# A change to a kernel

A Trainium2 kernel in raw Bass. Each change is traced through the code before it is run; then its result is given, and at the end why.

## The inputs

From the reference program:

~~~python
D_MODEL = 1024
BATCH = 1
SEQ = 256
DEPTH = 2
HEAD_DIM = 64
N_MIXERS = 2
DSW_GROUPS = ((128, 1), (512, 4), (2048, 16))
DSW_N_GROUPS = len(DSW_GROUPS)
DSW_HEADS_PER_GROUP = D_MODEL // (2 * HEAD_DIM)
DSW_HEADS = DSW_N_GROUPS * DSW_HEADS_PER_GROUP
DSW_OUT_WIDTH = DSW_HEADS_PER_GROUP * HEAD_DIM
MOBA_HEADS = D_MODEL // HEAD_DIM
MOBA_BLOCK = 256
MOBA_TOPK = 3
MOBA_Q_CHUNK = 32
D_FF = 4 * D_MODEL
REL_BUCKETS = 32
REL_MAX_DISTANCE = 2048
BIAS_HEADS = max(DSW_HEADS, MOBA_HEADS)
N_A_LAYERS = (DEPTH + 1) // 2
N_B_LAYERS = DEPTH // 2
EPS = 1e-6
NEG = -1e30
SCALE = HEAD_DIM ** -0.5
CTX_LEN = 256
GRID_W = 64
ROPE_THETA = 10000.0
QBLK = 128
A_HEADS = (D_MODEL // 2) // HEAD_DIM
A_KV_HEADS = A_HEADS // 4
A_WIDTH = A_HEADS * HEAD_DIM
B_WIDTH = D_MODEL - A_WIDTH
CONV_WIDTH = 31
AB_IN = A_WIDTH + 2 * A_KV_HEADS * HEAD_DIM + 2 * B_WIDTH
C_HEADS = (D_MODEL // 2) // HEAD_DIM
C_KV_HEADS = C_HEADS // 4
C_WIDTH = C_HEADS * HEAD_DIM
WINDOW = 128
def setup_inputs(seed=0):
    out = dict(first_inputs(seed))
    for name, value in second_inputs(seed + 1).items():
        if name != "x":
            out[name + "_2"] = value
    return out
def setup_inputs(seed=0):
    import zlib
    import numpy as np
    out = dict(_drawn_inputs(seed))
    spreads = {}
    factors = {'norm_mix': 4.647,
     'norm_ffn': 3.232,
     'a_q_gain': 8.0,
     'a_k_gain': 8.0,
     'b_q_gain': 8.0,
     'b_k_gain': 8.0,
     'ctx_2': 3.723,
     'mod_b_2': 2.802,
     'ln1_g_2': 8.0,
     'ln2_g_2': 5.759,
     'q_norm_a_2': 8.0,
     'k_norm_a_2': 8.0,
     'conv_b_2': 8.0,
     'conv_ln_g_2': 8.0,
     'conv_ln_b_2': 8.0,
     'q_norm_c_2': 8.0,
     'k_norm_c_2': 22.826,
     'sink_c_2': 8.0,
     'pool_scale_2': 8.0,
     'rt_grp_b_2': 8.0,
     'rt_exp_b_2': 8.0}
    for name, (base, spread) in spreads.items():
        noise = np.random.default_rng([zlib.crc32(name.encode()), seed]).standard_normal(out[name].shape)
        drawn = base * np.exp(spread * noise) if base else spread * noise
        out[name] = jnp.asarray(drawn.astype(out[name].dtype))
    for name, factor in factors.items():
        out[name] = (out[name] * factor).astype(out[name].dtype)
    return out
~~~

## The kernel

This version passes the check below. Parts that the changes do not touch are left out, as marked.

~~~python
from contextlib import ExitStack
import numpy as np
import concourse.bass as bass
from concourse import mybir
def Record(**fields):
    return type("Record", (), fields)
F32, I32, U32 = mybir.dt.float32, mybir.dt.int32, mybir.dt.uint32
ALU, ACT, AX = mybir.AluOpType, mybir.ActivationFunctionType, mybir.AxisListType.X
P = 128
D = 1024
KD = D // P
SEQ = CTX = 256
# ... lines 13 to 16 left out
BANK = 512
# ... lines 18 to 30 left out
NE = EG * EPG
CAP = 64
# ... lines 33 to 37 left out
MID = 8
# ... lines 39 to 121 left out
    def tiles(self, n, trips=1):
# ... lines 123 to 140 left out
def build(nc, ins, out):
    ctx = ExitStack()
    with ctx:
# ... lines 144 to 151 left out
        def shared(kind, **totals):
            if kind not in kinds:
                kinds[kind] = (sems(kind, " ".join(totals)), {n: 0 for n in totals})
            sem_set, base = kinds[kind]
            before = Record(**base)
            for n, total in totals.items():
                base[n] += total
            return sem_set, before
# ... lines 160 to 171 left out
        modrow = sb("modrow", [P, BANK])
# ... lines 173 to 177 left out
        PS = ctx.enter_context(nc.psum_tensor("PS", [P, 8, BANK], F32))
# ... lines 179 to 202 left out
        rows_d = dram("rows_d", (SEQ + CTX, 4, D))
        mod_d = dram("mod_d", (2, 2, 6 * D))
        R = Ring()
# ... lines 206 to 209 left out
        for l in range(2):
            head = R.tiles(5)
            body = R.tiles(16)
            tail = R.tiles(7)
# ... lines 214 to 230 left out
        used = [sem(f"tile_used{s}") for s in range(RING)]
# ... lines 232 to 235 left out
        def tile_used(eng, tile, i=0):
            eng.wait_ge(used[tile.slot], use(tile, i) + 1)
# ... lines 238 to 270 left out
        def act_norm_sums(act, n, tiles=(0, 1)):
# ... lines 272 to 275 left out
        def act_norm_sum(act, n, t):
# ... lines 277 to 279 left out
            root(act, n.root[:, t:t + 1], n.total[:, t:t + 1], D).then_inc(n.s.root, 1)
# ... lines 281 to 298 left out
        def norm_out(eng, n, half):
            for k in range(4 * half, 4 * half + 4):
# ... lines 301 to 309 left out
                elif b is None:
                    eng.tensor_scalar(dst, src, g, None, ALU.mult).then_inc(n.s.out, 1)
                else:
                    eng.tensor_scalar(dst, src, g, b, ALU.mult, ALU.add).then_inc(n.s.out, 1)
# ... lines 314 to 399 left out
        def dve_qkv(dve, q, between=None):
            own = own_steps(dve)
            for u, w in enumerate(q.units):
# ... lines 403 to 418 left out
                if w.qk.rope is None:
                    for c in range(w.qk.dup):
                        ins = dve.tensor_tensor(dst[:, :, c, :], src, inv, ALU.mult)
# ... lines 422 to 436 left out
                for c in range(w.qk.dup):
                    ins = dve.tensor_tensor(dst[:, :, c, :], r[1], r[2], ALU.add)
# ... lines 439 to 537 left out
        def dve_pairs(dve, a, between=None):
# ... lines 539 to 555 left out
            def plain_tops(i):
# ... lines 557 to 559 left out
                dve.tensor_scalar(pair_col(3, i), pair_col(0, i), -SCALE, None, ALU.mult).then_inc(s.top, 1)
            for i in range(n + 2):
# ... lines 562 to 570 left out
                if i < n:
# ... lines 572 to 578 left out
                    for u in range(2):
                        p = a.probs(i, u)
                        dve.tensor_scalar(p, p, pair_col(2, i)[:, u:u + 1], None, ALU.mult).then_inc(s.normed, 1)
# ... lines 582 to 615 left out
        def dve_proj(dve, x, units=None):
            for u, w in enumerate(x.units):
# ... lines 618 to 622 left out
                if w.gate is not None:
                    dve.tensor_tensor(gated, src, w.gate, ALU.mult).then_inc(x.s.gated, 1)
# ... lines 625 to 636 left out
        def pe_ffn(pe, f, tail=None):
# ... lines 638 to 673 left out
            for j in range(1, FF_TILES - 3):
                first, mod_a, mod_b, second = T.body[4 * (j - 1):4 * j]
# ... lines 676 to 696 left out
        def act_ffn(act, f, tail=None):
# ... lines 698 to 711 left out
        def dve_ffn(dve, f, rows=None, tail=None):
            s, b0 = f.s, f.b
            def hidden_out(j):
                for b in range(2):
                    dve.wait_ge(s.relu, b0.relu + 2 * j + b + 1)
                    dve.tensor_tensor(hiddenT[:, j % 2, 2 * b:2 * b + 2, :].rearrange("p a b -> p (a b)"),
                                      relu[:, b, :], relu[:, b, :], ALU.mult).then_inc(s.hidden, 1)
            def mod_part(r, b, tile, i, ks):
                base = b0.mod_step + (2 * r + b) * MOD_STEPS
                for k in ks:
                    for v in range(2):
# ... lines 723 to 725 left out
                        else:
                            dve.wait_ge(s.mod_step, base + n - 1)
                            ins = dve.scalar_tensor_tensor(acc, w, silu_c[:, k, v:v + 1], acc, ALU.mult, ALU.add)
                        ins.then_inc(used[tile.slot] if n == MOD_STEPS else s.mod_step, 1)
            def mod_row(r):
# ... lines 731 to 734 left out
                dve.tensor_tensor(modrow[:, :], PS[:, 2 + r % 2, :], modbias[:, :], ALU.add).then_inc(s.mod_row, 1)
# ... lines 736 to 759 left out
        def pool_ffn(pool, f):
            s, b0 = f.s, f.b
            for r in range(MOD_N // 2):
                if r:
                    pool.wait_ge(s.mod_row, b0.mod_row + r)
                for b in range(2):
                    cols = slice((2 * r + b) * BANK, (2 * r + b + 1) * BANK)
                    pool.dma_start(modbias[64 * b:64 * b + 64, :],
                                   ins["mod_b_2"][f.l:f.l + 1, cols].to_broadcast([64, BANK])).then_inc(s.mod_bias, 16)
                pool.wait_ge(s.mod_row, b0.mod_row + r + 1)
                for b in range(2):
                    cols = slice((2 * r + b) * BANK, (2 * r + b + 1) * BANK)
                    pool.dma_start(mod_d[f.l, :, cols], modrow[64 * b:64 * b + 64:32, :]).then_inc(s.mod_out, 16)
# ... lines 773 to 859 left out
        def mid_used(eng, tile):
            if tile.slot is None:
                eng.wait_ge(tile.done, tile.done_at)
            else:
                tile_used(eng, tile)
        def pe_moe(pe, m):
# ... lines 866 to 895 left out
            def gate_up(u, gate, up, gate_done, up_done):
                xT = XgT[:, u, :].rearrange("p (k c) -> p k c", k=KD)
                gate, up = columns_of(gate), columns_of(up)
                for k in range(KD):
                    g = pe.matmul(PS[0:CAP, u, :], xT[:, k, :], gate[k], start=(k == 0), stop=(k == KD - 1))
                    if k == KD - 1:
                        g.then_inc(gate_done, 1) if gate_done is not None else None
# ... lines 903 to 910 left out
            def down(u, tile, done):
# ... lines 912 to 919 left out
            def inner(e, u, tiles, i=0):
                gate, up = tiles
# ... lines 922 to 925 left out
            def outer(e, u, dn, i=0):
                pe.wait_ge(s.hT, b0.hT + e + 1)
                pe.wait_ge(s.y_copied, b0.y_copied + e + 1)
# ... lines 929 to 949 left out
            def middle(e, M):
                for u, gate, up, dn in ((1, M.gate_a, M.up_a, M.down_a), (0, M.gate_b, M.up_b, M.down_b)):
                    pe.wait_ge(s.xT, b0.xT + e + 1)
                    mid_ready(pe, gate)
                    mid_ready(pe, up)
                    gate_up(u, gate, up, mid_done(gate), mid_done(up))
                    tokens_in(1 - u, MID + 1)
                    pe.wait_ge(s.hT, b0.hT + e)
                    pe.wait_ge(s.y_copied, b0.y_copied + e)
                    mid_ready(pe, dn)
                    down(1 - u, dn, mid_done(dn))
                    hidden_turned(e)
                    e += 1
            with pe.Fori(0, MID) as i:
                both(i, W.body)
            middle(2 * MID + 1, m.mid)
            with pe.Fori(MID + 1, NE // 2 - 1) as i:
# ... lines 967 to 971 left out
            inner(NE - 1, 1, W.tail[0:2])
            outer(NE - 2, 0, W.tail[2])
            hidden_turned(NE - 1)
            outer(NE - 1, 1, W.tail[3])
            o = m.o
            with pe.If(extra > 0):
                with pe.Fori(0, extra) as i:
                    gate, up, dn = m.T.over
                    pe.wait_ge(o.gathered, (i + 1) * 16)
                    turn_x(0, o.step)
                    pe.wait_ge(o.step, i * STEPS + X_OUT)
                    pe.wait_ge(o.full, (i + 1) * 32)
                    gate_up(0, gate, up, None, o.step)
                    pe.wait_ge(o.step, i * STEPS + HIDDEN)
                    turn_h(o.step)
                    pe.wait_ge(o.step, i * STEPS + H_OUT)
                    pe.wait_ge(o.down_full, (i + 1) * 16)
                    down(0, dn, o.down)
                    pe.wait_ge(o.step, i * STEPS + Y_COPIED)
        def combine_order(T):
            return (2, 3, 0, 1)[4 - T:] if T == 4 else (0, 1)
        def act_moe(act, m):
# ... lines 994 to 1001 left out
            act.wait_ge(s.group_top, b0.group_top + 1)
            for t in range(T):
                act.activation(m.gexp[:, t, :], m.logits[:, t, 0:EG], ACT.Exp, bias=m.ngtop[:, t:t + 1],
# ... lines 1005 to 1011 stand in the diff
            spare_load(act, m, "gate_b", 1)
            def x_out(u, done):
                act.copy(XgT[:, u, :], PS[:, 4 + u, :]).then_inc(done, 1)
            def swish_gate(u, done):
                act.activation(swish[CAP:P, :], PS[0:CAP, u, :], ACT.Silu).then_inc(done, 1)
            def y_out(u, done):
                act.copy(Yo[:, u, :], PS[:, 2 + u, :]).then_inc(done, 1)
            def gate_out(u, gate, i=0):
# ... lines 1020 to 1025 stand in the diff
                y_out(u, s.y_copied)
            W, last = m.T, NE // 2 - 1
            gate_out(0, W.head[0])
            gate_out(1, W.body[0])
            rows_out(0, W.body[2], first=True)
            gate_out(0, W.body[3])
            rows_out(1, W.body[5], first=True)
            def both(i, B):
                gate_out(1, B[0], i)
                rows_out(0, B[2], i)
                gate_out(0, B[3], i)
                rows_out(1, B[5], i)
            def middle(M):
# ... lines 1039 to 1047 stand in the diff
            with act.Fori(MID + 1, last) as i:
                both(i, W.rest)
# ... lines 1050 to 1056 stand in the diff
            o = m.o
            with act.If(extra > 0):
                with act.Fori(0, extra) as i:
                    act.wait_ge(o.step, i * STEPS + X_TURNED)
# ... lines 1061 to 1069 stand in the diff
            act.wait_ge(s.weights_ready, b0.weights_ready + 1)
            for n, t in enumerate(combine_order(T)):
                act.wait_ge(s.fetched[n], (b0.fetched0, b0.fetched2)[n // 2] + 16)
                act.activation(fetched[:, n, 0, :], fetched[:, n, 0, :], ACT.Copy, scale=m.wts[:, 0, t:t + 1])\
                   .then_inc(s.weighted, 1)
        def dve_moe(dve, m, first=None, after=None):
            s, b0, T, n = m.s, m.b, m.tiles, 2 * m.tiles
            step = own_steps(dve)
            def do(ins):
                step(ins)
                step.wait()
            def over(a, shape, *axes):
                for x in axes:
                    a = a.unsqueeze(x)
                return a.to_broadcast(shape)
            def flat(a):
                return a.rearrange("p a b -> p (a b)")
            dve.memset(Xg[0:CAP], 0.0).then_inc(s.cleared, 1)
            do(dve.memset(m.picked[:, T, :], 0.0))
            dve.wait_ge(s.logits, b0.logits + T // 2)
            dve.wait_ge(s.weights, b0.weights + 64)
            do(dve.tensor_tensor(m.logits, PS[:, 4, 0:T * (EG + NE)].rearrange("p (t e) -> p t e", t=T),
                                 over(m.rb, [P, T, EG + NE], 1), ALU.add))
            groups, shape = m.logits[:, :, 0:EG], [P, T, EG]
            do(dve.tensor_reduce(m.gtop, groups, AX, ALU.max))
            do(dve.tensor_tensor(m.gmark, groups, over(m.gtop, shape, 2), ALU.is_equal))
            do(dve.tensor_tensor(m.gmark, m.gmark, over(C("first"), shape, 1), ALU.mult))
            do(dve.tensor_reduce(m.gsel, m.gmark, AX, ALU.max))
            shape = [P, T, NE]
            do(dve.tensor_tensor(m.masked, over(C("group"), shape, 1), over(m.gsel, shape, 2), ALU.not_equal))
            do(dve.scalar_tensor_tensor(m.masked, m.masked, NEG, m.logits[:, :, EG:], ALU.mult, ALU.add))
            for t in range(T):
                do(dve.max(m.etop[:, t, :], m.masked[:, t, :]))
                do(dve.max_index(m.eidx[:, t, :], m.etop[:, t, :], m.masked[:, t, :]))
            do(dve.tensor_copy(m.esel, m.eidx[:, :, 0:2].rearrange("p t j -> p j t")))
            hot = m.hot.rearrange("p j t e -> p (j t) e")
            do(dve.tensor_tensor(hot, over(C("expert"), [P, n, NE], 1), over(flat(m.esel), [P, n, NE], 2),
                                 ALU.is_equal))
            dve.tensor_tensor(m.picked[:, 0:T, :], m.hot[:, 0], m.hot[:, 1], ALU.add).then_inc(s.picked, 1)
            dve.tensor_scalar(m.ngtop, m.gtop, -1.0, None, ALU.mult).then_inc(s.group_top, 1)
            dve.tensor_tensor(m.gap, m.etop[:, :, 1], m.etop[:, :, 0], ALU.subtract).then_inc(s.expert_gap, 1)
            code = [C("token")[:, 4 * j:4 * j + T] for j in range(2)]
            for j in range(2):
                do(dve.tensor_tensor(m.hot_token[:, j], m.hot[:, j], over(code[j], shape, 2), ALU.mult))
            dve.wait_ge(s.rank, b0.rank + 1)
            rank = PS[:, 5, 0:T * NE].rearrange("p (t e) -> p t e", t=T)
            for j in range(2):
                do(dve.tensor_tensor(m.tmp[:, j], m.hot[:, j], rank, ALU.mult))
            tmp, pos, turn = m.tmp.rearrange("p j t e -> p (j t) e"), flat(m.pos), flat(m.turn_no)
            do(dve.tensor_reduce(pos, tmp, AX, ALU.add))
            dve.tensor_tensor(m.slot_hot, over(C("slot"), [P, n, CAP], 1), over(pos, [P, n, CAP], 2),
                              ALU.is_equal).then_inc(s.placed, 1)
            full = T * P // CAP - 1
            do(dve.tensor_copy(m.count, PS[:, 5, T * NE:(T + 1) * NE]))
            do(dve.tensor_tensor(m.more[:, :, 0:full], over(m.count, [P, NE, full], 2),
                                 over(C("full")[:, 0:full], [P, NE, full], 1), ALU.is_gt))
            do(dve.tensor_reduce(m.extra, m.more[:, :, 0:full], AX, ALU.add))
            def rows_of(first, last, idx_done, row_done):
                dve.wait_ge(s.ids, b0.ids + 1 + 2 * (first > 0))
                idx_done(dve.tensor_scalar(m.idx[0:CAP, first:last], PS[0:CAP, 7, first:last], -0.25, PLACES / 4,
                                           ALU.mult, ALU.add))
                dve.wait_ge(s.ids, b0.ids + 2 + 2 * (first > 0))
                row_done(dve.tensor_scalar(m.row[:, first:last], PS[:, 7, first:last], -2.0, C("half"),
                                           ALU.mult, ALU.add))
            rows_of(0, NE, lambda ins: ins.then_inc(s.routed, 1), lambda ins: ins.then_inc(s.row_known, 1))
            def place_overflow():
                x = m.extra
                for i in range(5):
                    y, d = m.scan[i % 2], 1 << i
                    dve.tensor_copy(y[:, 0:d], x[:, 0:d])
                    do(dve.tensor_tensor(y[:, d:], x[:, d:], x[:, 0:NE - d], ALU.add))
                    x = y
                through = x
                do(dve.tensor_tensor(m.before, through, m.extra, ALU.subtract))
                start, blk, slot = flat(m.start), flat(m.blk), flat(m.slot)
                do(dve.tensor_tensor(tmp, hot, over(m.before, [P, n, NE], 1), ALU.mult))
                do(dve.tensor_reduce(start, tmp, AX, ALU.add))
                marks = m.more.rearrange("p a b -> p (a b)")[:, 0:n * full].rearrange("p (a b) -> p a b", b=full)
                do(dve.tensor_tensor(marks, over(pos, [P, n, full], 2), over(C("full")[:, 0:full], [P, n, full], 1),
                                     ALU.is_ge))
                do(dve.tensor_reduce(turn, marks, AX, ALU.add))
                do(dve.tensor_scalar(blk, turn, 0.0, -float(PLACES), ALU.is_equal, ALU.mult))
                do(dve.tensor_tensor(blk, blk, turn, ALU.add))
                do(dve.scalar_tensor_tensor(blk, start, -1.0, blk, ALU.add, ALU.add))
                do(dve.scalar_tensor_tensor(slot, turn, -float(CAP), pos, ALU.mult, ALU.add))
                do(dve.tensor_tensor(m.over_hot, over(C("block"), [P, n, OVER], 1), over(blk, [P, n, OVER], 2),
                                     ALU.is_equal))
                for j in range(2):
                    part = m.over_hot[:, j * T:(j + 1) * T, :]
                    do(dve.tensor_tensor(part, part, over(code[j], [P, T, OVER], 2), ALU.mult))
                dve.tensor_tensor(m.slot_hot, over(C("slot"), [P, n, CAP], 1), over(slot, [P, n, CAP], 2),
                                  ALU.is_equal).then_inc(s.placed, 1)
                r = slice(0, 1)
                do(dve.tensor_tensor(m.full_before[r], over(through[r], [1, OVER, NE], 1),
                                     C("over")[r].rearrange("p (b e) -> p b e", b=OVER), ALU.is_le))
                do(dve.tensor_reduce(m.regsf[r, 0:OVER], m.full_before[r], AX, ALU.add))
                do(dve.tensor_scalar(m.regsf[r, 0:OVER], m.regsf[r, 0:OVER], float(NE - 1), None, ALU.min))
                do(dve.tensor_copy(m.regsf[r, OVER:OVER + 1], through[r, NE - 1:NE]))
                dve.tensor_copy(m.regs[r], m.regsf[r]).then_inc(s.routed, 1)
            def weights():
                dve.wait_ge(s.expert_exp, b0.expert_exp + 1)
                dve.wait_ge(s.group_exp, b0.group_exp + T)
                do(dve.scalar_tensor_tensor(m.den, m.ratio, 1.0, m.gsum, ALU.add, ALU.mult))
                do(dve.reciprocal(m.wts[:, 0, :], m.den))
                do(dve.tensor_tensor(m.wts[:, 1, :], m.wts[:, 0, :], m.ratio, ALU.mult))
                dve.sem_inc(s.weights_ready, 1)
            def hidden(u, done):
                dve.tensor_tensor(hid[CAP:P, :], PS[CAP:P, u, :], swish[CAP:P, :], ALU.mult).then_inc(done, 1)
            def h_out(done):
                dve.tensor_copy(hidT.rearrange("p a b -> p (a b)"), PS[:, 6, 0:4 * CAP]).then_inc(done, 1)
            def tokens_out(e, u):
                dve.wait_ge(s.x_turned, b0.x_turned + e + 1)
                dve.tensor_copy(XgT[:, u, :], PS[:, 4 + u, :]).then_inc(s.xT, 1)
            def hidden_out(e, u, up, i=0):
                dve.wait_ge(s.swish, b0.swish + e + 1)
                tile_used(dve, up, i)
# ... lines 1186 to 1191 stand in the diff
            hidden_out(0, 0, m.T.head[1])
            weights()
# ... lines 1194 to 1210 stand in the diff
            with dve.Fori(MID + 1, NE // 2 - 1) as i:
                both(i, m.T.rest)
            rows_of(NE, NB, lambda ins: ins.then_inc(s.routed, 1), lambda ins: ins.then_inc(s.row_known, 1))
# ... lines 1214 to 1219 stand in the diff
                    dve.wait_ge(o.step, i * STEPS + SWISH)
                    dve.wait_ge(o.step, i * STEPS + GATE_UP)
# ... lines 1222 to 1236 stand in the diff
        def router_loads(pool, m):
            pool.dma_start(m.rw[:, :, 0:EG], ins["rt_grp_w_2"][m.l].rearrange("(k p) e -> p k e", p=P))\
                .then_inc(m.s.weights, 16)
            pool.dma_start(m.rw[:, :, EG:], ins["rt_exp_w_2"][m.l].rearrange("(k p) e -> p k e", p=P))\
                .then_inc(m.s.weights, 16)
            pool.dma_start(m.rb[:, 0:EG], ins["rt_grp_b_2"][m.l:m.l + 1, :].to_broadcast([P, EG]))\
                .then_inc(m.s.weights, 16)
            pool.dma_start(m.rb[:, EG:], ins["rt_exp_b_2"][m.l:m.l + 1, :].to_broadcast([P, NE]))\
                .then_inc(m.s.weights, 16)
        def pool_moe(pool, m, beside=None, gates_in=None):
# ... lines 1247 to 1250 left out
            def gather(u, blk, done):
                pool.indirect_dma_start(out=Xg[0:CAP, u, :], out_offset=None, in_=tokens_d,
                                        in_offset=bass.IndirectOffsetOnAxis(ap=m.idx[0:CAP, blk:blk + 1], axis=0),
                                        bounds_check=SEQ + CTX - 1, oob_is_err=False).then_inc(done, 16)
            def scatter(u, blk, done):
                pool.indirect_dma_start(out=half_rows,
                                        out_offset=bass.IndirectOffsetOnAxis(ap=m.row[:, blk:blk + 1], axis=0),
                                        in_=Yo[:, u, :], in_offset=None,
                                        bounds_check=8 * (SEQ + CTX) - 1, oob_is_err=False).then_inc(done, 16)
            half_rows = rows_d.rearrange("t j (h c) -> (t j h) c", h=2)
            pool.wait_ge(s.cleared, b0.cleared + 1)
            for e in range(NE + 4):
                if e < NE:
# ... lines 1264 to 1269 stand in the diff
                    pool.wait_ge(s.routed, b0.routed + 3)
                    extra = pool.value_load(m.regs[0:1, OVER:OVER + 1], min_val=0, max_val=m.over)
                    pool.wait_ge(s.x_turned, b0.x_turned + NE - 1)
                    with pool.If(extra > 0):
                        gather(0, NE, m.o.gathered)
                if e >= 4:
                    if e == 4:
# ... lines 1277 to 1283 stand in the diff
            pool.wait_ge(s.row_known, b0.row_known + 2)
            o = m.o
            def overflow_rows(i):
                with pool.If(extra > i):
                    if i:
                        gather(0, NE + i, o.gathered)
                    pool.wait_ge(o.step, i * STEPS + Y_COPIED)
                    scatter(0, NE + i, o.y_stored)
                    pool.wait_ge(o.y_stored, (i + 1) * 16)
                    if i + 1 < m.over:
                        overflow_rows(i + 1)
            overflow_rows(0)
            for u in range(2):
                pool.wait_ge(s.y_stored[u], b0.y_stored0 + NE // 2 * 16)
            pool.sem_inc(s.stored, 1)
# ... lines 1299 to 1304 stand in the diff
        kT2 = area(12288, 2, SEQ + CTX)
        v2 = area(13312, 4, P)
        W2 = 15872
        rope_bufs = dict(normed=area(W2, 3, BANK), squares=area(W2 + 1536, 2, BANK),
# ... lines 1309 to 1313 left out
        gates = area(10240, 2, D)
# ... lines 1315 to 1318 left out
            return modT[:, c:c + KD]
        def gain_of(l, j, which):
            c = ((l * 2 + j) * 2 + which) * KD
            return modg[:, c:c + KD]
# ... lines 1323 to 1329 stand in the diff
        L = second[0]
        L.nc = norm_stage(cx, XT[:, :, SEQ:SEQ + CTX], gain_of(0, 1, 0), shift_of(0, 1, 0),
                          [(s_cx, 16)] + mod_ready)
        L.nx = norm_stage(hx, XT[:, :, 0:SEQ], gain_of(0, 0, 0), shift_of(0, 0, 0), f_b.done + mod_ready)
# ... lines 1334 to 1345 left out
        L.qc = qkv_stage(XT, attention_units(Tq, Tk, (2, 3), (2, 3), "q_norm_a_2", "k_norm_a_2"), hold=True, **rope_bufs)
        L.q = qkv_stage(XT, attention_units(Tq, Tk, (0, 1), (0, 1), "q_norm_a_2", "k_norm_a_2"), **rope_bufs)
        def grouped_steps(tiles, out, keys_of, bias_of=None):
            steps = []
            for p in range(4):
                kv = p // 2
                for t in range(tiles):
                    k0, k1 = keys_of(t)
                    halves = [slice(u * HD, (u + 1) * HD) for u in range(2)]
                    steps.append(Record(
                        pair=p, width=k1 - k0, out=out[:, p, t * P:(t + 1) * P],
                        scores=[(u, 0, qT2[h, p, t * P:(t + 1) * P], kT2[h, kv, k0:k1]) for u, h in enumerate(halves)],
# ... lines 1358 to 1378 left out
        DIAGS = 2 * D // P
# ... lines 1380 to 1382 left out
        L.at = second_attention(grouped_steps(4, ot_ab, lambda t: (0, 512) if t < 2 else (SEQ, SEQ + CTX)),
                                L.qc.done + L.q.done + glu_done, 6, biased=False)
# ... lines 1385 to 1389 left out
        L.pr = proj_stage(lambda k: ot_ab[:, k, :] if k < 4 else MT[:, k, :], out_units(T_abo, (2, 3), (0, 1)),
                          L.at.done, temp=area(12288, 2, BANK))
        L.nc2 = norm_stage(cx, XT[:, :, SEQ:SEQ + CTX], gain_of(0, 1, 1), shift_of(0, 1, 1),
                           [(L.pr.s.added, L.pr.b.added + 4)])
        L.nx2 = norm_stage(hx, XT[:, :, 0:SEQ], gain_of(0, 0, 1), shift_of(0, 0, 1), L.pr.done)
        L = second[1]
        L.nc = norm_stage(cx, XT[:, :, SEQ:SEQ + CTX], gain_of(1, 1, 0), shift_of(1, 1, 0), [])
        L.nx = norm_stage(hx, XT[:, :, 0:SEQ], gain_of(1, 0, 0), shift_of(1, 0, 0), [], bank=4, col=8,
                          spare=area(12544, D))
# ... lines 1399 to 1401 left out
        L.q = qkv_stage(XT, units, **rope_bufs)
# ... lines 1403 to 1411 left out
        L.at = second_attention(
            grouped_steps(2, MT1, lambda t: (0, 512), lambda t: band[:, t:t + 1, :]),
            L.q.done + [(s_band.loaded, 16), (s_nsinks, 1)], 7,
            sinks=lambda p, u, sign: sinks[:, (1 - sign) // 2, 2 * p:2 * p + 2][:, u if isinstance(u, slice) else slice(u, u + 1)])
        L.pr = proj_stage(lambda k: MT1[:, k, :], out_units(T_cdo, (0, 1)), L.at.done + [(s_pool.out, 4)])
        L.nx2 = norm_stage(hx, XT[:, :, 0:SEQ], gain_of(1, 0, 1), shift_of(1, 0, 1), L.pr.done)
        Xg = area(4096, 2, D)
# ... lines 1419 to 1421 left out
        hidT = area(12288, 4, CAP)
        Yo = area(12544, 2, BANK)
        token_rows = area(6144, 2, D)
# ... lines 1425 to 1427 left out
        spare_pieces = (
            dict(down_a=[(area(0, 4, D), 0)],
                 gate_b=[(modacc[:, :, :], 0), (xn[:, :, :].rearrange("p a (b c) -> p (a b) c", c=BANK), 4)],
                 up_b=[(eighths(16576, 4), 0), (eighths(10240, 4), 4)]),
            dict(gate_a=[(eighths(8192, 4), 0), (eighths(15616, 4), 4)],
                 down_a=[(area(0, 4, D), 0)],
                 gate_b=[(modacc[:, :, :], 0), (xn[:, :, :].rearrange("p a (b c) -> p (a b) c", c=BANK), 4)],
                 up_b=[(eighths(17664, 3), 0), (modbias[:, :].rearrange("p (a b) -> p a b", a=1), 3),
                       (eighths(10240, 4), 4)]))
        def moe_stage(l, tiles, T):
            m = Record(l=l, tiles=tiles, T=T, over=blocks_most(tiles * P) - NE)
            m.blocks = NE + m.over
            T2, E = tiles // 2 * 16, NE // 2 * 16
            m.s, m.b = shared("moe", token_turned=tiles, token_copied=tiles, token_stored0=T2, token_stored1=T2,
                              weights=64, logits=tiles // 2, group_top=1, group_exp=tiles, expert_gap=1, expert_exp=1,
                              picked=1, rank=1, placed=2, ids=4, routed=3, row_known=2, cleared=1, gathered0=E, gathered1=E,
# ... lines 1444 to 1450 stand in the diff
            all_loaded = m.b.spare_loaded + 16 * sum(len(pieces) for pieces in spare_pieces[l].values())
            m.spare = {}
            for n, part in enumerate([p for p in ("gate_a", "down_a", "gate_b", "up_b") if p in spare_pieces[l]]):
                pieces = spare_pieces[l][part]
                columns = [piece[:, k, :] for piece, _ in pieces for k in range(piece.shape[1])]
                m.spare[part] = Record(slot=None, pieces=pieces, columns=columns, rows=pieces[0][0],
                                       loaded=m.s.spare_loaded, loaded_at=all_loaded,
                                       done=m.s.spare_used, done_at=m.b.spare_used + n + 1)
            m.mid = Record(**{**T.mid, **m.spare})
            m.s.gathered, m.s.y_stored = (m.s.gathered0, m.s.gathered1), (m.s.y_stored0, m.s.y_stored1)
            m.s.fetched = (m.s.fetched0, m.s.fetched1, m.s.fetched2, m.s.fetched3)
            m.s.token_stored = (m.s.token_stored0, m.s.token_stored1)
            n, col = 2 * tiles, [RT]
            def take(*shape, dt=None):
# ... lines 1465 to 1467 left out
                return a if dt is None else a.bitcast(dt)
            m.rw = modrow[:, 0:KD * (EG + NE)].rearrange("p (k e) -> p k e", k=KD)
            m.rb = modrow[:, KD * (EG + NE):(KD + 1) * (EG + NE)]
# ... lines 1471 to 1482 left out
            m.slot_hot, m.over_hot = take(n, CAP), take(n, OVER)
# ... lines 1484 to 1488 left out
        moes = [moe_stage(0, 4, T_moe[0]),
                moe_stage(1, 2, T_moe[1])]
        second[1].nc.ready = [(moes[0].s.combined, moes[0].b.combined + 2), (s_mod.copied, 2), (s_mod.gain, 8)]
        second[1].nx.ready = moes[0].done
        fetched = area(0, 4, 2, D)
# ... lines 1494 to 1534 left out
        def _(sp):
            def load(tile, src, i=0):
                assert tile.first or isinstance(i, int)
                if tile.first:
                    sp.wait_ge(used[tile.slot], use(tile, i))
# ... lines 1540 to 1545 left out
            def ffn_loads(l, T):
                w1, w2, mw = ins["ffn_w1"][l], ins["ffn_w2"][l], ins["mod_w_2"][l]
                def rows(j):
# ... lines 1549 to 1563 left out
            sp.dma_start(hx[:, :, :], ins["x"][0].rearrange("(t p) d -> p t d", p=P)).then_inc(s_x, 16)
            sp.dma_start(const[:, :], ins["shape_table"]).then_inc(s_const, 16)
            load(T_aqkv[0], columns(ins["a_w_qkv"][0], 0))
            sp.wait_ge(s_diag, 32)
# ... lines 1568 to 1583 left out
            def moe_loads(m):
# ... lines 1585 to 1606 left out
                sp.wait_ge(m.s.routed, m.b.routed + 2)
                extra = sp.value_load(m.regs[0:1, OVER:OVER + 1], min_val=0, max_val=m.over)
                def overflow_loads(i):
                    with sp.If(extra > i):
                        e = sp.value_load(m.regs[0:1, i:i + 1], min_val=0, max_val=NE - 1)
                        for n, (t, (name, k)) in enumerate(zip(m.T.over, names)):
                            sp.wait_ge(used[t.slot], t.times)
# ... lines 1614 to 1616 left out
                        sp.wait_ge(m.o.full, 32 * (i + 1))
                        sp.wait_ge(m.o.down_full, 16 * (i + 1))
                        sp.wait_ge(m.o.down, i + 1)
# ... lines 1620 to 1631 left out
            for n, t in enumerate(combine_order(2)):
                sp.wait_ge(moes[1].s.combined, moes[1].b.combined + n + 1)
                sp.dma_start(out[0][t * P:(t + 1) * P, :], hx[:, t, :]).then_inc(s_out, 16)
            sp.wait_ge(s_out, 32)
        @block.tensor
        def _(pe):
# ... lines 1638 to 1654 left out
            def turn_mod(l, bank):
                pe.wait_ge(s_mod.rows, 16 * (l + 1))
# ... lines 1657 to 1775 left out
        def _(act):
# ... lines 1777 to 1862 left out
            act.wait_ge(moes[0].s.combined, moes[0].b.combined + 3)
# ... lines 1864 to 1885 left out
        def _(dve):
# ... lines 1887 to 1925 left out
            def rope_tables(L):
                dve.wait_ge(L.s.rope_loaded, L.b.rope_loaded + 48)
                for v in range(2):
                    gain = rope_gain[:, v, :]
                    tab = rope_tab[:, v, 0, :].rearrange("p (t d) -> p t d", t=2)
                    dve.tensor_tensor(tab, rope_src[:, 0, :].rearrange("p (t d) -> p t d", t=2),
                                      gain.unsqueeze(1).to_broadcast([P, 2, HD]), ALU.mult).then_inc(L.s.rope_ready, 1)
                    tab = rope_tab[:, v, 1, :].rearrange("p (t d) -> p t d", t=2)
                    src = rope_src[:, 1, :].rearrange("p (t d) -> p t d", t=2)
                    for a, b in ((0, HD // 2), (HD // 2, 0)):
                        dve.tensor_tensor(tab[:, :, a:a + HD // 2], src[:, :, a:a + HD // 2],
                                          gain[:, b:b + HD // 2].unsqueeze(1).to_broadcast([P, 2, HD // 2]),
                                          ALU.mult).then_inc(L.s.rope_ready, 1)
# ... lines 1939 to 1947 left out
            def gated(stream, c):
# ... lines 1949 to 1951 left out
                dve.tensor_tensor(glu[:, c, stream, TAPS // 2:TAPS // 2 + SEQ], PS[:, 4 + 2 * (c % 2), 0:SEQ],
                                  sig[:, c % 2, 0:SEQ], ALU.mult).then_inc(s_glu.out, 1)
# ... lines 1954 to 1971 left out
            dve.wait_ge(L0.s.rope_ready, L0.b.rope_ready + 6)
# ... lines 1973 to 1996 left out
            dve.wait_ge(L0.s.gate1, L0.b.gate1 + 32)
# ... lines 1998 to 2012 left out
            dve.wait_ge(L1.s.rope_ready, L1.b.rope_ready + 6)
# ... lines 2014 to 2016 left out
            dve.tensor_scalar(sinks[:, 1, :], sinks[:, 0, :], -1.0, None, ALU.mult).then_inc(s_nsinks, 1)
            dve.wait_ge(s_nsinks, 1)
            dve_pairs(dve, L1.at)
            dve.wait_ge(L1.s.gate1, L1.b.gate1 + 16)
# ... lines 2021 to 2025 left out
        def _(pool):
# ... lines 2027 to 2050 left out
            def mod_rows(l):
                pool.dma_start(modrows[0:96, l, :], mod_d[l].rearrange("j (r c) -> (j r) c", c=P))\
                    .then_inc(s_mod.rows, 16)
# ... lines 2054 to 2061 left out
            L0, L1 = second
            def rope_loads(L, q_name, k_name):
                pool.dma_start(rope_src.rearrange("p a b -> p (a b)"), ins["shape_rope"]).then_inc(L.s.rope_loaded, 16)
                for v, name in enumerate((q_name, k_name)):
                    pool.dma_start(rope_gain[:, v, :], ins[name][0:1, :].to_broadcast([P, HD]))\
                        .then_inc(L.s.rope_loaded, 16)
            def gate_loads(L, which, streams, sem):
                c = slice((3 * which + 2) * D, (3 * which + 3) * D)
                for j in range(streams):
                    pool.dma_start(gates[:, j, :], mod_d[L.l, j:j + 1, c].to_broadcast([P, D])).then_inc(sem, 16)
# ... lines 2072 to 2077 left out
            router_loads(pool, moes[0])
# ... lines 2079 to 2085 left out
            gate_loads(L0, 0, 2, L0.s.gate1)
            def next_layer():
                router_loads(pool, moes[1])
                rope_loads(L1, "q_norm_c_2", "k_norm_c_2")
            pool_moe(pool, moes[0], beside=next_layer, gates_in=lambda: gate_loads(L0, 1, 2, L0.s.gate2))
            at(pool, *moes[0].done)
            pool.dma_start(band.rearrange("p a b -> p (a b)"), ins["shape_window"].rearrange("p a b -> p (a b)"))\
                .then_inc(s_band.loaded, 16)
            pool.dma_start(pool_w, ins["pool_w_2"][0].rearrange("g c d -> c g d")).then_inc(s_band.weights, 16)
            pool.dma_start(sinks[:, 0, :], ins["sink_c_2"][0:1, :].to_broadcast([P, 8])).then_inc(s_band.sinks, 16)
            at(pool, *L1.nc.read)
# ... lines 2097 to 2103 stand in the diff
    nc = bacc.Bacc("TRN2", target_bir_lowering=False, num_devices=1)
    table, diag, rope, window, band = shape_constants()
    arrays = {name: np.ascontiguousarray(a) for name, a in inputs.items()}
    arrays.update(shape_table=table, shape_diag=diag, shape_rope=rope, shape_window=window, shape_pool=band)
    ins = {name: nc.dram_tensor(name, a.shape, mybir.dt.from_np(a.dtype), kind="ExternalInput").ap()
           for name, a in arrays.items()}
    out = nc.dram_tensor("out", (1, SEQ, D), F32, kind="ExternalOutput").ap()
    build(nc, ins, out)
    return run(nc, [arrays], core_ids=[0]).results[0]["out"]
~~~

## The check

Each version is built for the chip and then run in the instruction-level simulator with its race detector on. The run must end, and the outputs must be finite and agree with the reference within bounds. A version can fail by a data race, a semaphore race, a deadlock, NaN or inf, wrong values, a read of memory that it has not written, or a refusal by the build. The simulator fills memory that was never written with NaN and refuses most reads of bytes that still belong to an earlier tile.

## Change 1, to the kernel above

~~~diff
--- before.py
+++ after.py
@@ -1005,7 +1005,8 @@
                                accum_out=m.gsum[:, t:t + 1]).then_inc(s.group_exp, 1)
             act.wait_ge(s.expert_gap, b0.expert_gap + 1)
             act.activation(m.ratio, m.gap, ACT.Exp).then_inc(s.expert_exp, 1)
-            act.sem_inc(s.y_copied, 2)
+            if T == 4:
+                act.sem_inc(s.y_copied, 2)
             for u in range(2):
                 act.wait_ge(s.gathered[u], b0.gathered0 + 16)
             spare_load(act, m, "down_a", 0)
@@ -1020,6 +1021,8 @@
                 tile_used(act, gate, i)
                 swish_gate(u, s.swish)
             def rows_out(u, dn, i=0, first=False):
+                if T == 2:
+                    return
                 tile_used(act, dn, i)
                 if not first:
                     act.wait_ge(s.y_stored[u], b0.y_stored0 + i * 16)
@@ -1039,9 +1042,10 @@
                 for u, gate, dn in ((1, M.gate_a, M.down_a), (0, M.gate_b, M.down_b)):
                     mid_used(act, gate)
                     swish_gate(u, s.swish)
-                    mid_used(act, dn)
-                    act.wait_ge(s.y_stored[1 - u], b0.y_stored0 + MID * 16)
-                    y_out(1 - u, s.y_copied)
+                    if T == 4:
+                        mid_used(act, dn)
+                        act.wait_ge(s.y_stored[1 - u], b0.y_stored0 + MID * 16)
+                        y_out(1 - u, s.y_copied)
             with act.Fori(1, MID) as i:
                 both(i, W.body)
             middle(m.mid)
@@ -1050,7 +1054,7 @@
             act.wait_ge(s.routed, b0.routed + 2)
             extra = act.value_load(m.regs[0:1, OVER:OVER + 1], min_val=0, max_val=m.over)
             gate_out(1, W.tail[0])
-            for u in range(2):
+            for u in range(2 if T == 4 else 0):
                 tile_used(act, W.tail[2 + u])
                 act.wait_ge(s.y_stored[u], b0.y_stored0 + last * 16)
                 y_out(u, s.y_copied)
@@ -1061,9 +1065,10 @@
                     x_out(0, o.step)
                     act.wait_ge(o.step, i * STEPS + GATE_UP)
                     swish_gate(0, o.step)
-                    act.wait_ge(o.down, i + 1)
-                    act.wait_ge(s.y_stored[0], b0.y_stored0 + NE // 2 * 16)
-                    y_out(0, o.step)
+                    if T == 4:
+                        act.wait_ge(o.down, i + 1)
+                        act.wait_ge(s.y_stored[0], b0.y_stored0 + NE // 2 * 16)
+                        y_out(0, o.step)
                     act.wait_ge(o.y_stored, (i + 1) * 16)
             if T == 4:
                 act_root_table(act)
@@ -1186,6 +1191,22 @@
                 hidden(u, s.hidden)
                 dve.wait_ge(s.h_turned, b0.h_turned + e + 1)
                 h_out(s.hT)
+            def y_gated(u, done):
+                dve.tensor_tensor(Yo[:, u, :], PS[:, 2 + u, :], modrow[:, :], ALU.mult).then_inc(done, 1)
+            def rows_out(u, dn, i):
+                if T == 4:
+                    return
+                tile_used(dve, dn, i)
+                dve.wait_ge(s.y_stored[u], b0.y_stored0 + i * 16)
+                y_gated(u, s.y_copied)
+            def rows_out_mid(u, dn):
+                if T == 4:
+                    return
+                mid_used(dve, dn)
+                dve.wait_ge(s.y_stored[u], b0.y_stored0 + MID * 16)
+                y_gated(u, s.y_copied)
+            if T == 2:
+                dve.sem_inc(s.y_copied, 2)
             tokens_out(0, 0)
             place_overflow()
             tokens_out(1, 1)
@@ -1194,17 +1215,22 @@
             def both(i, B):
                 tokens_out(2 * i + 2, 0)
                 hidden_out(2 * i + 1, 1, B[1], i)
+                rows_out(0, B[2], i)
                 tokens_out(2 * i + 3, 1)
                 hidden_out(2 * i + 2, 0, B[4], i)
+                rows_out(1, B[5], i)
             def middle(e, M):
-                for u, up in ((1, M.up_a), (0, M.up_b)):
+                for u, up, dn in ((1, M.up_a, M.down_a), (0, M.up_b, M.down_b)):
                     tokens_out(e + 1, 1 - u)
                     dve.wait_ge(s.swish, b0.swish + e + 1)
                     mid_used(dve, up)
                     hidden(u, s.hidden)
                     dve.wait_ge(s.h_turned, b0.h_turned + e + 1)
                     h_out(s.hT)
+                    rows_out_mid(1 - u, dn)
                     e += 1
+            if T == 2:
+                dve.wait_ge(second[1].s.gate2, second[1].b.gate2 + 32)
             with dve.Fori(0, MID) as i:
                 both(i, m.T.body)
             middle(2 * MID + 1, m.mid)
@@ -1214,6 +1240,8 @@
             dve.wait_ge(s.routed, b0.routed + 2)
             extra = dve.value_load(m.regs[0:1, OVER:OVER + 1], min_val=0, max_val=m.over)
             hidden_out(NE - 1, 1, m.T.tail[1])
+            for u in range(2):
+                rows_out(u, m.T.tail[2 + u], NE // 2 - 1 if T == 2 else 0)
             o = m.o
             with dve.If(extra > 0):
                 with dve.Fori(0, extra) as i:
@@ -1222,15 +1250,23 @@
                     hidden(0, o.step)
                     dve.wait_ge(o.step, i * STEPS + H_TURNED)
                     h_out(o.step)
+                    if T == 2:
+                        dve.wait_ge(o.down, i + 1)
+                        dve.wait_ge(s.y_stored[0], b0.y_stored0 + NE // 2 * 16)
+                        y_gated(0, o.step)
             if first:
                 first()
-            dve.wait_ge(second[m.l].s.gate2, second[m.l].b.gate2 + 16 * (T // 2))
+            if T == 4:
+                dve.wait_ge(second[0].s.gate2, second[0].b.gate2 + 32)
             for n, t in enumerate(combine_order(T)):
                 res, rows = (hx, cx)[t // 2][:, t % 2, :], fetched[:, n]
                 dve.wait_ge(s.weighted, b0.weighted + n + 1)
+                if n == 0:
+                    dve.wait_ge(s.fetched_second, b0.fetched_second + 16)
                 do(dve.scalar_tensor_tensor(rows[:, 1, :], rows[:, 1, :], m.wts[:, 1, t:t + 1], rows[:, 0, :],
                                             ALU.mult, ALU.add))
-                do(dve.tensor_tensor(rows[:, 1, :], rows[:, 1, :], gates[:, t // 2, :], ALU.mult))
+                if T == 4:
+                    do(dve.tensor_tensor(rows[:, 1, :], rows[:, 1, :], gates[:, t // 2, :], ALU.mult))
                 dve.tensor_tensor(res, res, rows[:, 1, :], ALU.add).then_inc(s.combined, 1)
                 if after:
                     after(n)
@@ -1264,6 +1300,12 @@
                     if e >= 2:
                         pool.wait_ge(s.x_turned, b0.x_turned + e - 1)
                     gather(e % 2, e, s.gathered[e % 2])
+                if e == 2 and T == 2:
+                    c = 5 * D
+                    for h in range(2):
+                        pool.dma_start(modrow[h * CAP:(h + 1) * CAP, :],
+                                       mod_d[m.l, 0:1, c + h * BANK:c + (h + 1) * BANK].to_broadcast([CAP, BANK]))\
+                            .then_inc(second[1].s.gate2, 16)
                 if e == 6 and beside:
                     beside()
                 if e == NE:
@@ -1277,7 +1319,7 @@
                         pool.wait_ge(s.row_known, b0.row_known + 1)
                     pool.wait_ge(s.y_copied, b0.y_copied + e - 1)
                     scatter(e % 2, e - 4, s.y_stored[e % 2])
-                if e == NE + 2:
+                if e == NE + 2 and gates_in:
                     pool.wait_ge(s.spare_used, b0.spare_used + len(m.spare))
                     gates_in()
             pool.wait_ge(s.x_turned, b0.x_turned + NE)
@@ -1299,6 +1341,10 @@
         def fetch_rows(sp, m):
             sp.wait_ge(m.s.stored, m.b.stored + 1)
             for n, t in enumerate(combine_order(m.tiles)):
+                if n == 0:
+                    for j, done in enumerate((m.s.fetched[0], m.s.fetched_second)):
+                        sp.dma_start(fetched[:, 0, j, :], rows_d[t * P:(t + 1) * P, j, :]).then_inc(done, 16)
+                    continue
                 sp.dma_start(fetched[:, n, :, :], rows_d[t * P:(t + 1) * P, 0:2, :]).then_inc(m.s.fetched[n], 16)
         cx = area(8192, 2, D)
         qT2 = area(10240, 4, SEQ + CTX)
@@ -1323,7 +1369,7 @@
         second = [Record(l=l) for l in range(2)]
         for L in second:
             l = L.l
-            L.s, L.b = shared("layer", rope_loaded=48, rope_ready=6, gate1=16 * (2 - l), gate2=16 * (2 - l))
+            L.s, L.b = shared("layer", rope_loaded=48, rope_ready=6, gate1=16 * (2 - l), gate2=32)
         s_mod = sems("mod", "rows turned copied gain")
         s_cx = sem("ctx_loaded")
         mod_ready = [(s_mod.copied, 1), (s_mod.gain, 4)]
@@ -1444,7 +1490,7 @@
                               x_turned=NE, xT=NE, swish=NE, hidden=NE, h_turned=NE, hT=NE, y_copied=NE + 2,
                               y_stored0=E, y_stored1=E, stored=1, combined=tiles,
                               fetched0=16, fetched1=16, fetched2=8 * (tiles - 2), fetched3=8 * (tiles - 2),
-                              weighted=tiles, weights_ready=1, spare_used=3 + l,
+                              weighted=tiles, weights_ready=1, fetched_second=16, spare_used=3 + l,
                               spare_loaded=16 * sum(len(pieces) for pieces in spare_pieces[l].values()))
             m.o = sems(f"over{l}", "full down_full down gathered step y_stored")
             m.done = [(m.s.combined, m.b.combined + tiles)]
@@ -2097,7 +2143,7 @@
             pool.dma_start(pool_tab.rearrange("p a b c -> p (a b c)"), ins["shape_pool"]).then_inc(s_band.table, 16)
             at(pool, *L1.at.done)
             gate_loads(L1, 0, 1, L1.s.gate1)
-            pool_moe(pool, moes[1], gates_in=lambda: gate_loads(L1, 1, 1, L1.s.gate2))
+            pool_moe(pool, moes[1])
 def kernel(**inputs):
     import concourse.bacc as bacc
     from concourse.bass_utils import run_bass_kernel_spmd as run
~~~

### Trace

**1. The diff, hunk by hunk.**
- act_moe: the `sem_inc(s.y_copied, 2)` and every `y_out` (loop, middle, tail, overflow) remain only for T == 4, and their waits on `dn`, `y_stored` and `o.down` go with them.
- dve_moe: adds `y_gated` (PS bank 2+u times `modrow`, into `Yo`), `rows_out`, `rows_out_mid`, the `sem_inc` of 2, a `gate2` wait, tail calls and an overflow part.
- Combine: the gate multiply and the `gate2` wait become T == 4 only; a `fetched_second` wait is added.
- pool_moe: at e == 2 with T == 2, two DMAs write `modrow`; `gates_in` becomes optional.
- fetch_rows: n == 0 is split into two DMAs. Totals: `gate2=32`, `fetched_second=16`. The last call loses `gates_in`.

**2. Arithmetic and layout of the gate.** The old gate was `mod_d[1, 0, 5D:6D]`, since (3*1+2)*D = 5D. The new DMAs put columns 5D..5D+511 on partitions 0-63 and 5D+512..6D-1 on partitions 64-127. `half_rows` splits each row into h = 0, 1, and `m.row` adds `C("half")` per partition. `C("half")`'s values are in unprinted code, but the CAP split agrees with the half-row scatter. The gate distributes over the weighted sum of two experts. `y_gated` reads one PSUM input and one SBUF input, each [128, 512], and writes SBUF, which is legal on VectorE.

**3. Does the load into `modrow` destroy the router weights?** `m.rw` and `m.rb` alias `modrow`. The DMAs follow `wait_ge(s.x_turned, b0.x_turned + 1)`, so PE has turned the tokens of e = 0. Those tokens came through `gather`, which reads `m.idx`. DVE writes `m.idx` after reading logits from PSUM and `m.rb` under `do`. Both uses are finished, so the overwrite is safe. `router_loads(pool, moes[1])` was issued in layer 0, before this.

**4. Does `gate2` count correctly?** Layer 0 adds 2*16 = 32 through `gate_loads(L0, 1, 2, ...)`. Layer 1's base is 32, and two DMAs bring it to 64. DVE waits for `second[1].b.gate2 + 32` = 64, the full count. Pool reaches e == 2 without needing `y_copied`, since scatters start at e == 4. No cycle arises there.

**5. Does `y_copied` still balance?** In layer 1 DVE adds 2, then 16 copies in the body, 2 in the middle, 12 in the rest (i = 9..14) and 2 in the tail: 2 + 32 = NE + 2 with NE = 32. Layer 0's ACT increments end before its scatters, `stored`, fetches and `combined`, so the DVE increment in layer 1 cannot mix with them. The early 2 cannot release bank 2 or 3 under an ACT read: the first `down` also needs `hT`, which needs the first `swish`, issued later on ACT's FIFO.

**6. Does the new place on DVE make a circle in the loop?** At step e, PE does gate_up(e), down(e-1), hidden_turned(e). DVE does hidden(e), waits `h_turned`, h_out(e), then waits for down(e-1). PE issues down(e-1) before the turn, so it needs nothing later from DVE. For e = 17, down(16) needs `y_copied` at base + 17, which is y(14) copied, done two steps earlier. `y_stored` on trip i = 0 is the base, already met; on i = 5 it is 80, five scatters; in the middle 8*16 = 128. Pool scatters e-4 at step e once `y_copied` reaches e-1, and its gathers need only earlier tokens. The loop and the middle move on.

**7. ACT's removed waits.** Did they guard `swish`? gate_out(e) waits for the gate tile, whose matmul follows hidden_turned(e-1), and that waits for `hidden`(e-1). So `swish` is free. In the overflow ACT first waits on `o.step`, which PE raises only after its last `down`. The overflow still gets one `o.step` per y, now from DVE.

**8. The split fetch.** ACT waits for `fetched[0]` before scaling j = 0, and DVE waits for `fetched_second` before reading j = 1. Bases are 0 and 16. Later n keep one DMA and the `weighted` chain. `spare_used` no longer gates Pool, but the `gates` area is no longer written in layer 1.

**9. The tail.** The old lines keep two numbers apart: `tile_used(act, W.tail[2 + u])`, with i = 0, and `act.wait_ge(s.y_stored[u], b0.y_stored0 + last * 16)`. The new call is `rows_out(u, m.T.tail[2 + u], NE // 2 - 1 if T == 2 else 0)`. Inside, the one i = 15 goes into both `tile_used(dve, dn, i)` and `y_stored + i * 16`.
- `y_stored` wants 15*16 = 240: scatters 0, 2, ..., 28 for u = 0, correct and reachable.
- `tile_used` becomes `wait_ge(used[tile.slot], use(tile, 15) + 1)`.

Is a trip number of 15 valid for a tail tile? `i` is the loop index by which `use` advances the count of a looped tile. A tail tile is used once, and every other printed call on it (such as `hidden_out(NE - 1, 1, m.T.tail[1])`, `gate_out(1, W.tail[0])`, PE's `outer(NE - 1, 1, W.tail[3])`) leaves i at 0. The body of `use` is left out, so whether it ignores i for a one-trip tile cannot be read. If it scales with i, the target is about 15 uses beyond the tile's own.

**10. What follows if it scales.** After layer 1's tail only overflow tiles remain on the ring, so `used[slot]` cannot rise by 15. DVE stops before y(30); `y_copied` stops short of the last copies, Pool's scatter 30 never runs, `stored` never comes, and no output row is combined. That is a hang on every schedule. In layer 0 `rows_out` returns at once, so only layer 1 is exposed.

**11. Weighing.** Routing of the gate, counts, banks and the fetch all close. The open place is the trip number given to a single-use tail tile. The old code wrote the two waits out separately instead of calling its own `rows_out` with `last`, which speaks for `use` advancing with i. The forecast is a hang in the tail of the second layer, with a pass as the alternative if `use` ignores i there.

Verdict before the run: it deadlocks (chance of passing: 35 in 100).

### Result

The version deadlocked.

~~~text
DeadlockException: Deadlock detected!
simulate(): machine quiescent with 7 timeline(s) still parked — deadlock:
  The program has branches, so an instruction said to be still to come may never run.
  Core 0: DVE is stuck at I-9633 (EventSemaphore, just before kernel.py:1195): tile_used4 (Sem110) is 45 and must be >= 60. Everything found on this core that adds to it has run; DVE I-8042 (TensorScalarPtr, kernel.py:728) is the last in program order.
  Core 0: PL is stuck at I-10646 (RegisterMove, just before kernel.py:1292): moe_y_copied (Sem226) is 66 and must be >= 67. DVE I-9634 (TensorTensor, kernel.py:1195) would add 1, but comes 1 instruction after I-9633, where DVE is stuck; 1 more instruction would add to it.
  Core 0: PE is stuck at I-10747 (EventSemaphore): barrier_Pool_Activation_PE_DVE_SP_release (Sem97) is 0 and must be >= 1. PL I-10754 (EventSemaphore) would add 4, but comes 43 instructions after I-10646, where PL is stuck.
  Core 0: ACT is stuck at I-6765 (Activation, kernel.py:1078): moe_fetched0 (Sem231) is 16 and must be >= 32. SP I-1040 (DMACopy, kernel.py:1346) would add 16, but SP is stuck at it.
  Core 0: SP is stuck at I-1040 (DMACopy, kernel.py:1346): moe_stored (Sem229) is 1 and must be >= 2. PL I-10737 (EventSemaphore, just after kernel.py:1292) would add 1, but comes 39 instructions after I-10646, where PL is stuck.
~~~

## Trying a fix

Step 9 found this fault: trip 15 reaches `tile_used`, so DVE waits for `tile_used4` at 60 while it stands at 45, exactly 15 short. `moe_y_copied` therefore stays at 66, below Pool's 67. The tail needs trip 0 for its tiles and 15 only for `y_stored`.

~~~diff
--- before.py
+++ after.py
@@ -1241,6 +1241,8 @@
             extra = dve.value_load(m.regs[0:1, OVER:OVER + 1], min_val=0, max_val=m.over)
             hidden_out(NE - 1, 1, m.T.tail[1])
-            for u in range(2):
-                rows_out(u, m.T.tail[2 + u], NE // 2 - 1 if T == 2 else 0)
+            for u in range(2 if T == 2 else 0):
+                tile_used(dve, m.T.tail[2 + u])
+                dve.wait_ge(s.y_stored[u], b0.y_stored0 + (NE // 2 - 1) * 16)
+                y_gated(u, s.y_copied)
             o = m.o
             with dve.If(extra > 0):
~~~

The first tail wait falls from 60 to 45, which is already reached. The `y_stored` target stays base + 240, and two copies bring `y_copied` to 68, so Pool can finish and raise `stored`. Layer 0 still emits nothing there. The remaining risk lies in what the hang hid: the split fetch, the final combine without its gate multiply, the numeric comparison and the overflow path. Their counts close on paper, so a pass is likely. Chance of passing: 85 in 100.

The patched version passed the check.

The run confirms the repair: both tail copies go ahead, and the second layer's combine and output agree with the reference. It cures the fault; both tail waits remain, and no overlap or part of the change is given up. The 45 in the forecast rests on the left-out body of `use`, so it was likely rather than read. The output does not say whether an overflow block ran, and the patched version was not run on a chip.

## Why change 1 failed

The deciding rule comes from the code: a semaphore wait needs a value that some increment reaches. Before the change, ACT's tail gave the tile its default trip and the store count `last`, so both targets were reachable. The Trainium skill's page "Debugging Trainium Hangs" lists unsatisfiable semaphore waits as a cause of hangs, so a chip would hang too (not run).

The trace in hindsight. The forecast was right, and for the real cause: steps 9 and 10 decided it.

Step 8 is false where it says "the `gates` area is no longer written in layer 1": `gate_loads(L1, 0, 1, L1.s.gate1)` still writes it; only the second gate load went.

Steps 9 and 10 rested on the unprinted body of `use`; the gap of 15 bears out their reading. Step 2 rested on unprinted `C("half")` values, and step 7 on the unprinted body of `hidden_turned`. The patched version passes with both unchanged.

To carry over. When several waits are folded into one helper with a shared trip number, check at each call outside the loop that the number suits every wait: a once-used tile needs trip 0 even where a running store count needs 15.
